# A change to a kernel

A Trainium2 kernel in raw Bass. Each change is traced through the code before it is run; then its result is given, and at the end why.

## The inputs

From the reference program:

~~~python
D_MODEL = 1024
BATCH = 1
SEQ = 512
DEPTH = 1
N_MIXERS = 2
N_META = 16
FOX_HEADS = 16
FOX_HEAD_DIM = D_MODEL // FOX_HEADS
FOX_Q_BLOCK = 128
HGRN_EXPAND = 128
HGRN_HEADS = D_MODEL // HGRN_EXPAND
HGRN_DK = HGRN_EXPAND
HGRN_DV = D_MODEL // HGRN_HEADS
HGRN_CHUNK = 64
FFN_HIDDEN = -(-8 * D_MODEL // (3 * 256)) * 256
N_FOX = (DEPTH + N_MIXERS - 1) // N_MIXERS
N_HGRN = DEPTH // N_MIXERS
EPS = 1e-6
CHUNK = 64
D_CONV = D_MODEL
CONV_K = 31
SSM_EXPAND = 2
D_INNER = SSM_EXPAND * D_MODEL
SSM_HEADDIM = 64
SSM_HEADS = D_INNER // SSM_HEADDIM
SSM_GROUPS = 4
SSM_HPG = SSM_HEADS // SSM_GROUPS
SSM_STATE = 128
SSM_CONV_K = 4
N_BRANCHES = 2
IN_GLU = 2 * D_CONV
IN_Z = D_INNER
IN_XBC = D_INNER + 2 * SSM_GROUPS * SSM_STATE
IN_DT = SSM_HEADS
IN_GATE = N_BRANCHES * D_MODEL
D_IN_PROJ = IN_GLU + IN_Z + IN_XBC + IN_DT + IN_GATE
MOE_GROUPS = 8
MOE_EXPERTS_PER_GROUP = 8
N_EXPERTS = MOE_GROUPS * MOE_EXPERTS_PER_GROUP
MOE_TOP_K = 2
D_FF_EXPERT = D_MODEL // 2
def setup_inputs(seed=0):
    out = dict(first_inputs(seed))
    for name, value in second_inputs(seed + 1).items():
        if name != "x":
            out[name + "_2"] = value
    return out
def setup_inputs(seed=0):
    import zlib
    import numpy as np
    out = dict(_drawn_inputs(seed))
    spreads = {}
    factors = {'attn_norm': 6.557,
     'ffn_norm': 3.544,
     'fox_q_norm': 8.0,
     'fox_k_norm': 8.0,
     'b_ada_2': 2.958,
     'norm1_g_2': 7.913,
     'cv_dw_b_2': 8.0,
     'cv_ln_g_2': 8.0,
     'cv_ln_b_2': 8.0,
     'ssm_conv_b_2': 8.0,
     'd_skip_2': 168.803,
     'ssm_norm_g_2': 8.0,
     'norm2_g_2': 6.317,
     'b_grp_2': 8.0,
     'b_er_2': 8.0,
     'final_g_2': 23.86}
    for name, (base, spread) in spreads.items():
        noise = np.random.default_rng([zlib.crc32(name.encode()), seed]).standard_normal(out[name].shape)
        drawn = base * np.exp(spread * noise) if base else spread * noise
        out[name] = jnp.asarray(drawn.astype(out[name].dtype))
    for name, factor in factors.items():
        out[name] = (out[name] * factor).astype(out[name].dtype)
    return out
~~~

## The kernel

This version passes the check below. Parts that the changes do not touch are left out, as marked.

~~~python
from collections import namedtuple
from contextlib import ExitStack
import numpy as np
import concourse.bass as bass
from concourse import mybir
F32 = mybir.dt.float32
U32 = mybir.dt.uint32
I32 = mybir.dt.int32
F32R = mybir.dt.float32r
ALU = mybir.AluOpType
ACT = mybir.ActivationFunctionType
AX = mybir.AxisListType.X
T = 512
NM = 16
L = T + NM
# ... lines 16 to 22 left out
WC = 4096
# ... lines 24 to 30 left out
    out, at = {}, 0
# ... lines 32 to 36 left out
PO, PN = offsets(PARAM_COLS)
# ... lines 38 to 55 left out
class Banks:
    def __init__(self, ps, full, free):
        self.ps, self.full, self.free = ps, full, free
        self.turn, self.count, self.uses = 0, [0] * 8, {}
    def take(self, *key, bank=None, skip=()):
        if bank is None:
            while self.turn % 8 in skip:
                self.turn += 1
            bank = self.turn % 8
# ... lines 65 to 70 left out
class Once:
    def __init__(self, engine):
        self.engine, self.seen = engine, {}
    def wait_ge(self, sem, value):
        if self.seen.get(id(sem), 0) < value:
            self.seen[id(sem)] = value
            self.engine.wait_ge(sem, value)
class Count:
    def __init__(self, sem):
        self.sem, self.n = sem, 0
    def next(self):
        self.n += 1
        return self.sem
# ... lines 84 to 92 left out
    return ((nt - 1) // 2 + (nt > 11),) if nt % 2 == 1 and nt >= 3 else ()
def ada_between(half, nt):
    return (6,) if (half, nt) == (0, 3) else ()
def ada_done(half, nt):
# ... lines 97 to 102 stand in the diff
def state_tiles():
    out = []
    for g in range(4):
# ... lines 106 to 109 left out
def bank_table(ps):
    t = ps.take
    def norm(stage, j, skip=()):
        done = norm_at(stage, j)[0]
        if done is not None:
            for seg in range(2 if done < 8 else 1):
                t("nm", done, seg, skip=skip)
# ... lines 117 to 123 left out
        for nt in range(4 * c, 4 * c + 4):
# ... lines 125 to 131 left out
    for c in range(2):
        t("vm", c)
        for tt in range(4):
            t("v", c, tt)
        held = {ps("v", c, tt).bank for tt in range(4)}
        for kk in range(4):
            norm("v", 4 * c + kk, held)
        t("vs", c)
# ... lines 140 to 150 stand in the diff
            t("tm", m - 2, bank=7)
        if m >= 3 and (m - 3) % 4 == 0:
            t("o", (m - 3) // 4, bank=6)
    ps.turn = 0
    for nt in range(8):
# ... lines 156 to 158 left out
    for half, (k0, nk) in enumerate(HALVES):
        for nt in range(k0, k0 + nk):
# ... lines 161 to 167 left out
        for nt in range(8):
# ... lines 169 to 177 left out
        for what, nt in conv_tiles(q):
# ... lines 179 to 185 left out
    for tt in range(4):
# ... lines 187 to 190 left out
    for nt in range(2, NG):
# ... lines 192 to 201 left out
    for nt in range(8):
# ... lines 203 to 238 left out
    for nt in range(4):
# ... lines 240 to 244 left out
    for nt in range(4, 8):
# ... lines 246 to 249 left out
    for tt in range(4):
        t("lg", tt)
    held = {ps("lg", tt).bank for tt in range(4)}
    for nt in range(2, 8):
        t("mo", nt, skip=held)
        if nt in (5, 6):
# ... lines 256 to 281 left out
def weight_table(a, RG, RR, wf, wdt, sem):
    loads, grans, filled = [], [], [0, 0]
# ... lines 284 to 308 left out
        at = len(grans)
# ... lines 310 to 314 left out
    def tiles(*cols):
        ap = load(*[(1024 * i, (8, 128), wrows(a["w_in"], 0, 8, c, 128)) for i, c in enumerate(cols)])
        for i in range(len(cols)):
            grans.append((len(loads) - 1, ap[:, 1024 * i:1024 * (i + 1)].rearrange("p (k n) -> p k n", k=8)))
# ... lines 319 to 336 left out
        for nt in range(k0, k0 + n, 2):
# ... lines 338 to 347 left out
    at = {"ua": 1024, "ub": 0, "xbc": 6144, "cg": 7200}
    for q in range(4):
        for half in range(2):
# ... lines 351 to 371 left out
    for t, (_, raw) in enumerate(grans):
        _, nk, n = raw.shape
# ... lines 374 to 385 left out
    for nt in range(8):
# ... lines 387 to 389 left out
        for _ in range(3):
# ... lines 391 to 393 left out
        for nt in range(8):
            whole(what, nt)
    for half, (k0, nk) in enumerate(HALVES):
        for nt in range(k0, k0 + nk):
            whole("hg", nt)
            whole("hu", nt)
        for nt in range(8):
# ... lines 401 to 407 left out
    for nt in range(NG):
        whole("eg", nt)
    for nt in range(8, 12):
        whole("xbc", nt)
    for nt in range(8):
# ... lines 413 to 416 left out
        for _ in range(4):
# ... lines 418 to 420 left out
    for nt in range(8):
        whole("mo", nt)
    return out
def build_program(nc, a):
    with ExitStack() as ctx:
        sem = {n: ctx.enter_context(nc.semaphore(n)) for n in DMA_SEMS + SEMS}
        osem = {n: ctx.enter_context(nc.semaphore("o_" + n)) for n in LOOP_SEMS}
        full = [ctx.enter_context(nc.semaphore(f"full{b}")) for b in range(8)]
        free = [ctx.enter_context(nc.semaphore(f"free{b}")) for b in range(8)]
        parts = {}
        for name, off, n in [(f"r{off}", off, n) for off, n in PARTS_AT] + [("ring_r", 32768 + 2 * WC, 2 * WC)]:
            with ExitStack() as under:
                if off:
                    under.enter_context(nc.sbuf_tensor("before_" + name, [128, off], F32))
                parts[name] = under.enter_context(nc.sbuf_tensor(name, [128, n], F32R))
        A = ctx.enter_context(nc.sbuf_tensor("arena", [128, 32768], F32))
        RG = ctx.enter_context(nc.sbuf_tensor("ring", [128, 4 * WC], F32))
        CS = ctx.enter_context(nc.sbuf_tensor("consts_sb", [128, CN], F32))
        PR = ctx.enter_context(nc.sbuf_tensor("params_sb", [128, PN], F32))
        SCR = ctx.enter_context(nc.sbuf_tensor("scr", [128, 1640], F32))
        CBM = ctx.enter_context(nc.sbuf_tensor("cbm", [128, 512], F32))
        ST = ctx.enter_context(nc.sbuf_tensor("stat", [128, 16], F32))
        PS = ctx.enter_context(nc.psum_tensor("ps", [128, 8, 512], F32))
        RR = parts["ring_r"]
        PSF = PS[:, :, :].rearrange("p a b -> p (a b)")
        ps = Banks(PS, full, free)
# ... lines 447 to 453 left out
        def pc(name, k):
            at, _ = PO[name]
            return PR[:, at + k:at + k + 1]
        def view(off, *dims):
            v = A[:, off:off + int(np.prod(dims))]
            if len(dims) == 2:
                v = v.rearrange("p (a b) -> p a b", a=dims[0])
            return v
        def parts_at(off, n):
            return parts[f"r{off}"][:, :].rearrange("p (a b) -> p a b", a=n)
        def cols(x, a_):
            return x.rearrange("p (a b) -> p a b", a=a_)
        ident, ones, bones = C("ident"), C("ones"), C("bones")
        wf = cols(P("wf"), 8)
        loads, grans, GH, GL, ada_load, ssd_load = weight_table(a, RG, RR, wf, cols(P("wdt"), 8), sem)
        gran_done = granule_uses(ps, sem["gr_used"])
        assert len(gran_done) == len(grans)
        last_gran = {ld: t for t, (ld, _) in enumerate(grans)}
        TMP = [SCR[:, 0:528], SCR[:, 528:1056]]
        RST = SCR[:, 1056:1584]
        ACC = [RST, CBM[:, 0:512]]
        MEAN = CBM[:, :]
        SC = SCR[:, 1584:1592]
        MOD = SCR[:, 1592:1640]
        ADAP = view(30080, 1, 512)[:, 0, :]
        hT = view(0, 8, L)
        hnH, hnL = parts_at(4224, 8), parts_at(25984, 8)
# ... lines 481 to 495 stand in the diff
        hidH, hidL = parts_at(12416, 12), parts_at(18560, 12)
        AD, ADS = [A[:, 26752 + 512 * i:27264 + 512 * i] for i in range(2)], A[:, 27776:28288]
        HTM = [A[:, 24704 + 512 * i:25216 + 512 * i] for i in range(4)]
        TF = HTM[2:4]
        x2 = view(28672, 8, T)
        n1H, n1L = parts_at(0, 8), parts_at(4096, 8)
        UW = T + 30
        u_rows, cv = view(8192, 8, UW), view(12528, 8, T)
        cvH, cvL = parts_at(8192, 8), parts_at(12528, 8)
        ymix = view(28672, 8, T)
# ... lines 506 to 542 left out
        at = PO["cvw"][0], PO["wdt"][0]
# ... lines 544 to 547 left out
        XG = [A[:, 1024 * i:1024 * (i + 1)] for i in range(2)]
        XT = [view(2048 + 1024 * i, 8, 128) for i in range(2)]
        H13 = [A[:, 8192 + 512 * i:8192 + 512 * (i + 1)] for i in range(2)]
        YO = [A[:, 9216 + 512 * i:9216 + 512 * (i + 1)] for i in range(2)]
        HT = [view(10240 + 256 * i, 4, 64) for i in range(2)]
        SL = [view(10752 + 256 * i, 4, 64) for i in range(2)]
        EW = [A[:, 12288 + WC * i:12288 + WC * (i + 1)] for i in range(3)]
        OXG, OXT = XG[0][0:BLK, :], view(2048, 8, BLK)
        G2, FG = SCR[:, 0:512], A[:, 11264:12288]
        SS = KEEP[:, 16:20]
# ... lines 558 to 564 stand in the diff
            return x.rearrange("p (h d) -> p h d", d=64)
        def per_head(row, c, g):
            at = c * 32 + 8 * g
            return TK[:, row, at:at + 8].rearrange("p (h d) -> p h d", d=1).broadcast_to([128, 8, 64])
        def pick(n, h, m):
            return C("ident", 0, n)[:, h:h + 1].broadcast_to([n, m])
        n_sums = {"fin": 2}
        sums, n_rows, n_adds = {}, 0, 0
        for name, nk in [("x", 8), ("fn", 8), ("fin", 8), ("ln", 8)] + [(("gn", g), 4) for g in range(4)] + [("n2", 8)]:
            many = n_sums.get(name, 1)
# ... lines 575 to 586 left out
        def released(i):
            if i in last_gran:
                out = [(sem["gr_lo"], last_gran[i] + 1)]
# ... lines 590 to 603 left out
        ring9 = [(RG[:, i * WC:(i + 1) * WC], sem[f"w{i}"]) for i in range(4)] + [(A[:, 12288 + WC * i:12288 + WC * (i + 1)], sem[f"m{i}"]) for i in range(5)]
# ... lines 605 to 623 left out
        XO = Split(oH, oL, lambda k: (sem["o_lo"], k + 1))
        XF = Split(fH, fL, lambda k: lows["fn", k])
        XH = [Split(hidH, hidL, lambda k, k0=k0: (sem["hid_lo"], k0 + k + 1)) for k0, _ in HALVES]
# ... lines 627 to 637 left out
        def pe(e):
            w = Once(e)
            t_next = [0]
            def granule():
                t = t_next[0]
                t_next[0] += 1
                w.wait_ge(sem["gr_lo"], t + 1)
                return t, GH[t], GL[t]
            def tile(out, X, use, k0=0, first=True, last=True, between={}):
                t, wh, wl = granule()
# ... lines 648 to 675 left out
            def filler(out, n):
                for _ in range(n):
                    e.matmul(out, ones[:, 0:64], CS[:, 0:256], start=True, stop=True)
# ... lines 679 to 730 left out
            def head_norm(stage, j):
                i = norm_at(stage, j)[0]
                if i is not None:
                    if (stage, j) == ("k", 7):
                        fill(3, "nm", i, 0)
                    w.wait_ge(sem["nsq"], i + 1)
                    for seg, (s0, n) in enumerate(SEGL if i < 8 else SEGT):
                        u = ps("nm", i, seg)
                        w.wait_ge(u.free, u.n)
                        e.matmul(u.ap[:, :n], bones, TMP[i % 2][:, s0:s0 + n], start=True, stop=True).then_inc(u.full, 1)
# ... lines 741 to 747 left out
            e.matmul(u.ap[:, 0:NM], ones[0:NM, :], RST[0:NM, T:L], start=True, stop=True).then_inc(u.full, 1)
# ... lines 749 to 768 left out
            for c in range(2):
                ld = grans[9 + 4 * c][0]
                meta(ps("vm", c), ld, RG[:, (ld % 2) * WC:(ld % 2 + 1) * WC].rearrange("p (k n) -> p k n", k=8))
                for kk in range(4):
                    _, wh, wl = granule()
                    for tt in range(4):
# ... lines 775 to 778 left out
                        for k in range(2):
# ... lines 780 to 782 left out
                            m = e.matmul(u.ap, hnH[:, kx, sl], wl[:, k, :], start=False, stop=kx == 7)
# ... lines 784 to 787 left out
                    head_norm("v", 4 * c + kk)
                um, u = ps("vm", c), ps("vs", c)
                w.wait_ge(um.free, um.n + 1)
                w.wait_ge(u.free, u.n)
                e.matmul(u.ap[0:16], C("sel16"), ADAP, start=True, stop=True).then_inc(u.full, 1)
# ... lines 793 to 815 stand in the diff
                w.wait_ge(sem["pnorm"], 2 * m + 2)
# ... lines 817 to 828 stand in the diff
                u = ps("o", i)
                if qt == 0:
                    w.wait_ge(u.free, u.n)
# ... lines 832 to 837 left out
                for j in range(-1, qt + 1):
                    for hh in range(2):
                        h = 2 * i + hh
                        out = u.ap[64 * hh:64 * hh + 64, qt * 128:(qt + 1) * 128]
                        if j < 0:
                            ins = e.matmul(out, vm[:, 64 * h:64 * h + 64], PTM[m % 2][:, hh, :], start=True, stop=False)
                        else:
                            ins = e.matmul(out, v[:, j, 64 * h:64 * h + 64], PT[m % 2][:, hh, j * 128:(j + 1) * 128], start=False, stop=j == qt)
                ins.then_inc(pv_done(m)[0], 1)
            for b in range(8):
                w.wait_ge(free[b], ps.before[b])
# ... lines 849 to 860 stand in the diff
                whole("op", nt, X=XO)
                if nt == 6:
                    ada_columns(0)
# ... lines 864 to 945 left out
            e.matmul(u.ap[:, 0:128], ident[:, 127:128].broadcast_to([128, 128]), TK[:, 1, :], start=True, stop=True).then_inc(u.full, 1)
# ... lines 947 to 1013 left out
            def first_rows(j, half):
# ... lines 1015 to 1018 left out
                _, wh, wl = taken[j]
# ... lines 1020 to 1191 left out
        def act(e):
            w = Once(e)
            t_next = [0]
            def split_to(last):
                while t_next[0] <= min(last, len(grans) - 1):
# ... lines 1197 to 1205 left out
                    e.activation(GH[t], raw, ACT.Copy).then_inc(sem["gr_hi"], 1)
            used = [0]
# ... lines 1208 to 1210 left out
            def evict(dst, u, func, src=None, **how):
                w.wait_ge(u.full, u.n + 1)
                return e.activation(dst, u.ap if src is None else src, func, **how).then_inc(u.free, 1)
            def square_row(name, k, src, n, i=0, gain=1.0):
# ... lines 1215 to 1220 left out
                e.activation(square_of(name, k, i)[:, :n], src, ACT.Square, scale=gain).then_inc(sem["sq"], 1)
# ... lines 1222 to 1227 left out
            def head_norm(stage, j):
                done, new = norm_at(stage, j)
                if done is not None:
                    w.wait_ge(sem["nrm"], done)
                    for seg, (s0, n) in enumerate(SEGL if done < 8 else SEGT):
                        u = ps("nm", done, seg)
                        evict(RST[:, s0:s0 + n], u, ACT.Sqrt, src=u.ap[:, :n], scale=1.0 / 64, bias=C("eps"))
                if new is not None:
                    if new < 8:
                        x, n, u = kT[:, new, :], L, ps("k", new)
                        w.wait_ge(ps("ks", new // 4).free, ps("ks", new // 4).n + 1)
                    else:
                        x, n, u = qT[:, new - 8, :], T, ps("q", new - 8)
                    w.wait_ge(u.free, u.n + 1)
                    e.activation(TMP[new % 2][:, :n], x, ACT.Square).then_inc(sem["nsq"], 1)
# ... lines 1243 to 1249 left out
            for i in range(4):
                e.dma_start(hT[:, 2 * i:2 * i + 2, :], a["xT"][:, 2 * i:2 * i + 2, :]).then_inc(sem[f"in{i}"], 16)
# ... lines 1252 to 1262 left out
            for k in range(8):
                w.wait_ge(sem["hn"], k + 1)
                e.activation(hnH[:, k, :], TMP[k % 2][:, NM:L], ACT.Copy).then_inc(sem["hn_hi"], 1)
# ... lines 1266 to 1285 left out
            for c in range(2):
                split_to(used[0] + 3)
                to_adap(ps("vm", c), ps("vs", c))
                for kk in range(4):
                    next_tile()
                    if kk == 3:
                        for tt in range(4):
                            evict(v[:, tt, c * 512:(c + 1) * 512], ps("v", c, tt), ACT.Copy)
                    head_norm("v", 4 * c + kk)
            for nt in range(8):
# ... lines 1296 to 1306 stand in the diff
                    at = 128 * ((m - 2) % 4 + 1)
                    if m >= 4:
                        w.wait_ge(*pv_done(m - 4))
                    w.wait_ge(u.full, u.n + 1)
                    evict(PT[m % 2][:, :, 0:at], u, ACT.Copy, src=PS[:, 4:6, 0:at])
                    u = ps("tm", m - 2)
                    evict(PTM[m % 2], u, ACT.Copy, src=cols(u.ap[0:NM, 0:256], 2))
# ... lines 1314 to 1327 stand in the diff
            def high_fn(k):
                w.wait_ge(sem["hn"], 8 + k + 1)
                e.activation(fH[:, k, :], TF[k % 2], ACT.Copy).then_inc(sem["hn_hi"], 1)
            for nt in range(8):
                next_tile()
                if nt >= 2:
                    square_after(ps("op", nt - 2), "fn", nt - 2, hT[:, nt - 2, NM:L])
                if nt >= 1:
                    high_fn(nt - 1)
            square_after(ps("op", 6), "fn", 6, hT[:, 6, NM:L])
# ... lines 1338 to 1345 left out
            for half, (k0, nk) in enumerate(HALVES):
                for nt in range(k0, k0 + nk):
# ... lines 1348 to 1356 left out
                    e.activation(hidH[:, nt - k0, :], HTM[nt % 4], ACT.Copy).then_inc(sem["hid_hi"], 1)
# ... lines 1358 to 1426 left out
            root(ps("ln"), "ln", D)
            next_tile()
            for k in range(9):
                if k == 4:
                    next_tile()
                if k < 8:
                    w.wait_ge(sem["cvn"], k + 1)
                    e.activation(cv[:, k, :], cv[:, k, :], ACT.Silu, scale=pc("lng", k), bias=pc("lnb", k)).then_inc(sem["cv_s"], 1)
                if k >= 1:
                    w.wait_ge(sem["cv_s"], k)
                    e.activation(cvH[:, k - 1, :], cv[:, k - 1, :], ACT.Copy).then_inc(sem["cv_hi"], 1)
# ... lines 1438 to 1462 left out
            def pair_a(g, i):
# ... lines 1464 to 1466 left out
                for hh in range(2):
                    for c in range(4):
                        sl, at = slice(c * 128, (c + 1) * 128), c * 32 + 2 * p + hh
                        e.activation(m[:, hh, sl], m[:, hh, sl], ACT.Relu, bias=TK[:, 1, at:at + 1], scale=-1.0).then_inc(sem["mrel"], 1)
                w.wait_ge(sem["mrel"], 8 * p + 8)
                e.activation(m, m, ACT.Exp, scale=-1.0).then_inc(sem["mexp"], 1)
                e.activation(EB[p % 3], EB[p % 3], ACT.Exp).then_inc(sem["mexp"], 1)
            def gate(p):
                if p >= 2:
                    w.wait_ge(sem["yg"], p - 1)
                evict(ZB[p % 2], ps("z", p), ACT.Silu)
# ... lines 1478 to 1586 left out
            for tt in range(4):
                e.activation(n2t[tt].rearrange("t (k p) -> t p k", k=8), h2t[:, tt, :].rearrange("t (p k) -> t p k", k=8), ACT.Identity,
                             scale=ST[:, tt:tt + 1]).then_inc(sem["nrow"], 1)
# ... lines 1590 to 1617 left out
            def block(at, done):
                loop_wait(e, osem["h"], done)
                e.activation(H13[0].rearrange("t (k p) -> t p k", k=4), PS[:, 1, :].rearrange("t (p k) -> t p k", k=4), ACT.Copy).then_inc(osem["hc"], 1)
                loop_wait(e, osem["ht"], done)
                e.activation(SL[0], cols(PS[:, 2, :], 4)[:, :, 0:64], ACT.Silu).then_inc(osem["silu"], 1)
# ... lines 1623 to 1628 left out
            for tt in range(4):
# ... lines 1630 to 1633 left out
                e.activation(SS[:, tt:tt + 1], SS[:, tt:tt + 1], ACT.Sqrt, scale=1.0 / D, bias=C("eps")).then_inc(sem["fc_a"], 1)
# ... lines 1635 to 1637 left out
        def dve(e):
# ... lines 1639 to 1665 left out
            def low(name, k, dst, src, hi, hi_sem, value):
                w.wait_ge(hi_sem, value)
                e.tensor_tensor(dst, src, hi.bitcast(F32), ALU.subtract).then_inc(lows[name, k][0], 1)
            def head_norm(stage, j):
                i = norm_at(stage, j)[0]
                if i is None:
                    return
                k = i < 8
                x, gain, n = (kT[:, i, :], pc("kg", 0), L) if k else (qT[:, i - 8, :], pc("qg", 0), T)
                root_inverse([ps("nm", i, seg) for seg in range(2 if k else 1)], n)
                w.wait_ge(sem["param"], 16)
                e.scalar_tensor_tensor(x, x, gain, RST[:, :n], ALU.mult, ALU.mult).then_inc(sem["nrm"], 1)
# ... lines 1678 to 1720 left out
            e.memset(hnm[:, :, NM:32], 0.0).then_inc(d.next(), 1)
# ... lines 1722 to 1727 left out
            e.reciprocal(ST[0:NM, 4:5], ST[0:NM, 4:5]).then_inc(d.next(), 1)
            last()
            diagonal(ST[:, 0:4])
            e.tensor_scalar(RST[0:NM, T:L], C("ident", 0, NM)[:, 0:NM], ST[0:NM, 4:5], None, ALU.mult).then_inc(sem["dg"], 1)
# ... lines 1732 to 1734 left out
            def low_x(k):
                if k in on_dve["x"]:
                    low("x", k, hnL[:, k, :], TMP[k % 2][:, NM:L], hnH[:, k, :], sem["hn_hi"], k + 1)
            for k in range(8):
                if k >= 2:
                    w.wait_ge(*lows["x", k - 2])
                e.scalar_tensor_tensor(TMP[k % 2][:, NM:L], hT[:, k, NM:L], pc("attn_norm", k), ub.ap, ALU.mult, ALU.mult).then_inc(sem["hn"], 1)
                e.scalar_tensor_tensor(hnm[:, k, 0:NM], hT[:, k, 0:NM], pc("attn_norm", k), um.ap[:, 0:NM], ALU.mult, ALU.mult).then_inc(sem["hnm"], 1)
# ... lines 1743 to 1750 left out
            for c in range(2):
# ... lines 1752 to 1755 left out
                e.tensor_copy(kT[:, 4 * c:4 * c + 4, 0:NM], cols(u.ap[:, 0:64], 4)).then_inc(u.free, 1)
# ... lines 1757 to 1761 left out
            e.scalar_tensor_tensor(FL[:, 1, :], FL[:, 0, :], 0.0, FL[:, 3, :], ALU.min, ALU.subtract).then_inc(d.next(), 1)
            last()
            e.tensor_tensor_scan(cT, C("ones", 0, 16)[:, 0:1].broadcast_to([16, L]), FL[:, 1, :], 0.0, ALU.mult, ALU.subtract).then_inc(sem["cscan"], 1)
            w.wait_ge(sem["cscan"], 1)
            for c in range(2):
                for kk in range(4):
                    head_norm("v", 4 * c + kk)
                u = ps("vs", c)
                w.wait_ge(u.full, u.n + 1)
                e.tensor_copy(vm[:, c * 512:(c + 1) * 512], u.ap[0:16]).then_inc(u.free, 1)
            for nt in range(8):
                head_norm("q", nt)
# ... lines 1774 to 1780 stand in the diff
                    ln = NM + 128 * (qt + 1)
                    if m >= 3:
                        ut = ps("tm", m - 3)
# ... lines 1784 to 1794 stand in the diff
                if m < 32:
                    last()
# ... lines 1797 to 1814 stand in the diff
                if nt >= 2:
                    w.wait_ge(*lows["fn", nt - 2])
                e.tensor_scalar(TF[nt % 2], hT[:, nt, NM:L], pc("ffn_norm", nt), None, ALU.mult).then_inc(sem["hn"], 1)
# ... lines 1818 to 1833 left out
            for half, (k0, nk) in enumerate(HALVES):
# ... lines 1835 to 1850 left out
                for nt in range(8):
# ... lines 1852 to 1855 left out
                    e.tensor_tensor(hT[:, nt, NM:L], hT[:, nt, NM:L], u.ap, ALU.add).then_inc(u.free, 1)
# ... lines 1857 to 1860 left out
                    if half == 1:
                        w.wait_ge(u.free, u.n + 1)
                        e.tensor_scalar(x2[:, nt, :], hT[:, nt, NM:L], pc("final_norm", nt), None, ALU.mult).then_inc(sem["x2"], 1)
# ... lines 1864 to 1876 left out
            def low_n1(k):
                w.wait_ge(sem["n1_hi"], k + 1)
                e.scalar_tensor_tensor(n1L[:, k, :], TMP[k % 2][:, :T], modcol(0, k), n1H[:, k, :].bitcast(F32), ALU.add, ALU.subtract).then_inc(lows["n1", k][0], 1)
# ... lines 1880 to 1960 left out
            for k in range(8):
                e.tensor_tensor(cv[:, k, :], cv[:, k, :], MEAN, ALU.subtract).then_inc(sem["cvc"], 1)
# ... lines 1963 to 1970 left out
            r = factors(ps("ln"), ub, ST[:, 0:4])
            for k in range(10):
# ... lines 1973 to 1977 left out
                if k - 2 in on_dve["ln"]:
                    j = k - 2
                    low("ln", j, cvL[:, j, :], cv[:, j, :], cvH[:, j, :], sem["cv_hi"], j + 1)
# ... lines 1981 to 2050 left out
            def states(g, c):
# ... lines 2052 to 2055 left out
                else:
                    before = ps("st", g, c - 1)
# ... lines 2058 to 2160 left out
            e.tensor_tensor(eg, LG[:, :, 0:8], bc(gmax[:, :, 0:1], 8), ALU.subtract).then_inc(sem["rt_d"], 1)
# ... lines 2162 to 2168 left out
            for tt in range(4):
                e.tensor_reduce(el8[:, tt, :], msel[:, tt, :].rearrange("p (a b) -> p b a", b=8), AX, ALU.add).then_inc(d.next(), 1)
# ... lines 2171 to 2200 left out
            for i, seat in enumerate((tmp1, tmp2)):
                two_back()
                e.tensor_reduce(seat, OHS if i else msel, AX, ALU.add).then_inc(d.next(), 1)
# ... lines 2204 to 2222 left out
            e.scalar_tensor_tensor(YF, u.ap[:, 0:NE], C("half"), EMPTY, ALU.add, ALU.add).then_inc(u.free, 1)
# ... lines 2224 to 2233 left out
            e.tensor_tensor(VV, INC, NB, ALU.subtract).then_inc(d.next(), 1)
# ... lines 2235 to 2238 left out
            e.tensor_reduce(KEEP[:, 24:25], NB, AX, ALU.add).then_inc(sem["kp"], 1)
            vb = cols(VV, 1).broadcast_to([128, 4, 64])
            for i, seat in enumerate((tmp1, tmp2)):
                e.tensor_tensor(msel, OH[i], vb, ALU.mult).then_inc(d.next(), 1)
                last()
                e.tensor_reduce(s1, msel, AX, ALU.add).then_inc(d.next(), 1)
# ... lines 2245 to 2261 left out
            e.tensor_reduce(s1, eg, AX, ALU.add).then_inc(d.next(), 1)
            last()
            e.reciprocal(gp, s1).then_inc(d.next(), 1)
            e.tensor_tensor(eg, emax, bc(emax[:, :, 0:1], 8), ALU.subtract).then_inc(sem["rt_d"], 1)
            w.wait_ge(sem["rt_a"], 2)
            e.tensor_reduce(s1, eg, AX, ALU.add).then_inc(d.next(), 1)
# ... lines 2268 to 2311 left out
            def block(at, done):
                loop_wait(e, osem["xt"], done)
                e.tensor_tensor(OXT, cols(PS[:, 0, :], 8), by_row(SC2, BLK), ALU.mult).then_inc(osem["xtm"], 1)
# ... lines 2315 to 2317 left out
                e.tensor_tensor(HT[0], SL[0], cols(PS[:, 2, :], 4)[:, :, 64:128], ALU.mult).then_inc(osem["mul"], 1)
                loop_wait(e, osem["y"], done)
                e.tensor_tensor(YO[0], PS[:, 3, :], G2, ALU.mult).then_inc(osem["yc"], 1)
# ... lines 2321 to 2327 stand in the diff
            def normed(tt):
                w.wait_ge(sem["fc_a"], 2 * tt + 3)
                e.reciprocal(SS[:, tt:tt + 1], SS[:, tt:tt + 1]).then_inc(d.next(), 1)
# ... lines 2331 to 2339 left out
        def pool(e):
            w = Once(e)
            t_next = [0]
            def split_to(last):
                while t_next[0] <= min(last, len(grans) - 1):
                    t = t_next[0]
                    t_next[0] += 1
                    w.wait_ge(sem["gr_hi"], t + 1)
                    e.tensor_tensor(GL[t], grans[t][1], GH[t].bitcast(F32), ALU.subtract).then_inc(sem["gr_lo"], 1)
            def tiles(n):
                for _ in range(n):
                    used[0] += 1
                    split_to(used[0] + 2)
            used = [0]
            def low(dst, src, hi, hi_sem, value, done):
                w.wait_ge(hi_sem, value)
                e.tensor_tensor(dst, src, hi.bitcast(F32), ALU.subtract).then_inc(done, 1)
            def normed_low(name, nk, dst, src, hi, hi_sem):
                for k in range(nk):
                    if k not in on_dve[name]:
                        low(dst(k), src(k), hi(k), hi_sem, k + 1, lows[name, k][0])
            w.wait_ge(sem["const"], 16)
            for name in ("tok_d", "row0_d", "row1_d"):
                e.dma_start(a[name].rearrange("(p n) o -> p (n o)", p=128), ones[:, 0:OVER * BLK // 128].bitcast(U32)).then_inc(sem["ol"], 16)
# ... lines 2364 to 2370 stand in the diff
                for hh in range(2):
                    x = cols(nck(i)[:, hh, 400:912], 4)
# ... lines 2373 to 2391 stand in the diff
                    low(fL[:, k, :], TF[k % 2], fH[:, k, :], sem["hn_hi"], 8 + k + 1, lows["fn", k][0])
            for k0, nk in HALVES:
                for nt in range(k0, k0 + nk):
                    tiles(2)
                    low(hidL[:, nt - k0, :], HTM[nt % 4], hidH[:, nt - k0, :], sem["hid_hi"], nt + 1, sem["hid_lo"])
                tiles(16)
            tiles(33 + NG + 3)
            for k in range(8):
                if k == 4:
                    tiles(1)
                if k not in on_dve["ln"]:
                    low(cvL[:, k, :], cv[:, k, :], cvH[:, k, :], sem["cv_hi"], k + 1, lows["ln", k][0])
            tiles(8 + 30)
            def low_y(*rows):
                for i in rows:
                    j, k = divmod(i, 8)
                    low(yL[1 - j][:, k, :], (yT, y01)[j][:, k, :], yH[1 - j][:, k, :], sem["y_hi"], i + 1, lows["y", i][0])
# ... lines 2409 to 2413 left out
            for c in range(2):
                tiles(8 if c else 5)
                for j in range(4):
                    nt = 4 * c + j
                    low(mL[:, nt, :], ymix2[:, nt, :], mH[:, nt, :], sem["m_hi"], nt + 1, sem["m_lo"])
# ... lines 2419 to 2462 left out
                e.sem_inc(osem["next"], 1)
            over_blocks(e, over_count(e), block)
        def sp(e):
# ... lines 2466 to 2488 left out
            e.dma_start(dst[:, :, 256:512], src[:, :, 256:512]).then_inc(loads[0].slot, 16)
            def nck_rows(p):
                for at, c0, n in ((0, 0, 400), (400, NM, T)):
# ... lines 2492 to 2507 stand in the diff
                    e.dma_start(dst, src).then_inc(ld.slot, 16)
# ... lines 2509 to 2518 stand in the diff
                ap, s, _ = matrix(what, ex)
                if i < 2:
                    for rs, value in released(len(loads) - 2 + i):
# ... lines 2522 to 2536 left out
                loop_wait(e, osem["next"], done)
# ... lines 2538 to 2549 left out
            e.sem_inc(osem["next"], 1)
            over_blocks(e, n, block)
            e.wait_ge(osem["next"], n + 1)
# ... lines 2553 to 2569 left out
        at, n = CO[name]
# ... lines 2571 to 2591 left out
        at, n = PO[name]
# ... lines 2593 to 2647 left out
~~~

## The check

Each version is built for the chip and then run in the instruction-level simulator with its race detector on. The run must end, and the outputs must be finite and agree with the reference within bounds. A version can fail by a data race, a semaphore race, a deadlock, NaN or inf, wrong values, a read of memory that it has not written, or a refusal by the build. The simulator fills memory that was never written with NaN and refuses most reads of bytes that still belong to an earlier tile.

## Change 1, to the kernel above

~~~diff
--- before.py
+++ after.py
@@ -97,6 +97,11 @@
     return () if nt == 12 else ada_after(nt - 1)
 def ada_out(half, nt):
     return {(0, 0): (5,), (0, 4): (6,), (1, 0): (11,)}.get((half, nt), ())
+GATE_STEPS = (3, 3, 2, 1, 2, 1, 1, 1, 2, 1, 1, 1, 2, 1, 1, 1, 2, 1, 1, 1, 2, 1, 1, 1, 2, 1, 1, 1, 1, 1, 1, 2, 2, 2, 0)
+AHEAD = 2
+def gate_done(m):
+    before, after = sum(GATE_STEPS[:m]), sum(GATE_STEPS[:m + 1])
+    return AHEAD + after // 8 - 1 if after // 8 > before // 8 else None
 def conv_tiles(q):
     out = [(what, nt) for nt in (2 * q, 2 * q + 1) for what in ("ua", "ub")]
     return out + [(what, nt) for what in ("xbc", "cg") for nt in (2 * q, 2 * q + 1)]
@@ -140,11 +145,12 @@
     for nt in range(8):
         t("q", nt)
         norm("q", nt)
-    for nt in range(8):
+    for nt in range(AHEAD):
         t("g", nt)
-        if nt < 2:
-            norm("g", nt)
+        norm("g", nt)
     ps.before = list(ps.count)
+    for nt in range(AHEAD, 8):
+        t("g", nt, bank=3)
     for m in range(32 + 3):
         if 2 <= m < 34:
             t("t", m - 2, bank=4)
@@ -481,15 +487,15 @@
         hnm = cols(CBM[:, 0:256], 8)
         kT, v = view(8448, 8, L), view(13696, 4, D)
         vm = view(31184, 1, D)[0:NM, 0, :]
-        qT, gT = view(17792, 8, T), view(21888, 8, T)
+        qT = view(17792, 8, T)
         oH, oL = parts_at(8448, 8)[:, :, 0:T], parts_at(17792, 8)
         FL = view(30656, 4, L)[0:16]
         cT = FL[:, 0, :]
-        NCK = [view(25984 + 1824 * i, 2, 912) for i in range(2)]
-        NCK0 = cols(RG[:, WC:WC + 1824], 2)
-        PB = [[SCR[:, 0:528], SCR[:, 528:1056]], [SCR[:, 1056:1584], A[:, 4224:4752]], [A[:, 4752:5280], A[:, 5280:5808]]]
-        PT = [view(12672, 2, 512), view(5808, 2, 512)]
-        PTM = [view(6832 + 256 * i, 2, 128)[0:NM] for i in range(2)]
+        NCK = [view(21888 + 1824 * i, 2, 912) for i in range(2)]
+        PB = [cols(SCR[:, 0:1056], 2), view(1056, 2, L), view(0, 2, L)]
+        PT = [view(12672, 2, 512), view(2112, 2, 512)]
+        PTM = [view(3136 + 256 * i, 2, 128)[0:NM] for i in range(2)]
+        GB = [A[:, 3648:4160], A[:, 32240:32752], SCR[:, 1056:1568]]
         NMX, SUM = CBM[:, 256:320], CBM[:, 320:384]
         fH, fL = parts_at(4224, 8), parts_at(28672, 8)
         RB = A[:, 8320:8832]
@@ -558,7 +564,9 @@
         Y = [[A[:, 12288 + 2048 * tt + 1024 * i:12288 + 2048 * tt + 1024 * (i + 1)] for i in range(2)] for tt in range(4)]
         OUT = [A[:, 20480 + 1024 * tt:20480 + 1024 * (tt + 1)] for tt in range(4)]
         def nck(p):
-            return NCK[p % 2] if p else NCK0
+            return NCK[p % 2]
+        def gate_rows(i):
+            return GB[i % 3]
         def modcol(j, k):
             return MOD[:, 8 * j + k:8 * j + k + 1]
         def by8(x):
@@ -793,23 +801,40 @@
             for nt in range(8):
                 whole("q", nt, X=XN)
                 head_norm("q", nt)
-            for nt in range(8):
+            for nt in range(AHEAD):
                 whole("g", nt, X=XN)
-                if nt < 2:
-                    head_norm("g", nt)
+                head_norm("g", nt)
+            gate = {"nt": AHEAD, "k": 0}
+            def gate_steps(n):
+                for _ in range(n):
+                    nt, k = gate["nt"], gate["k"]
+                    u = ps("g", nt)
+                    if k == 0:
+                        gate["w"] = granule()
+                        w.wait_ge(u.free, u.n)
+                    _, wh, wl = gate["w"]
+                    e.matmul(u.ap, wh[:, k, :], hnH[:, k, :], start=k == 0, stop=False)
+                    e.matmul(u.ap, wh[:, k, :], hnL[:, k, :], start=False, stop=False)
+                    ins = e.matmul(u.ap, wl[:, k, :], hnH[:, k, :], start=False, stop=k == 7)
+                    if k == 7:
+                        ins.then_inc(u.full, 1)
+                    gate["nt"], gate["k"] = (nt + 1, 0) if k == 7 else (nt, k + 1)
             def scores(m):
                 i, qt = divmod(m, 4)
                 ln = NM + 128 * (qt + 1)
                 n = min(ln, 512)
                 w.wait_ge(sem["sdone"], m)
                 w.wait_ge(sem["nrm"], 8 + i + 1)
-                for hh in range(2):
-                    r = slice(64 * hh, 64 * hh + 64)
-                    ins = e.matmul(PS[:, 2 * hh, 0:n], qT[r, i, qt * 128:(qt + 1) * 128], kT[r, i, 0:n], start=True, stop=True)
+                q = [qT[64 * hh:64 * hh + 64, i, qt * 128:(qt + 1) * 128] for hh in range(2)]
+                k = [kT[64 * hh:64 * hh + 64, i, :] for hh in range(2)]
                 if ln > 512:
+                    e.matmul(PS[:, 2, 0:NM], q[0], k[0][:, 512:ln], start=True, stop=True)
+                    e.matmul(PS[:, 1, 0:n], q[1], k[1][:, 0:n], start=True, stop=True)
+                    e.matmul(PS[:, 0, 0:n], q[0], k[0][:, 0:n], start=True, stop=True)
+                    ins = e.matmul(PS[:, 2, NM:2 * NM], q[1], k[1][:, 512:ln], start=True, stop=True)
+                else:
                     for hh in range(2):
-                        r = slice(64 * hh, 64 * hh + 64)
-                        ins = e.matmul(PS[:, 2 * hh + 1, 0:ln - 512], qT[r, i, qt * 128:(qt + 1) * 128], kT[r, i, 512:ln], start=True, stop=True)
+                        ins = e.matmul(PS[:, hh, 0:n], q[hh], k[hh][:, 0:n], start=True, stop=True)
                 ins.then_inc(sem["qk"], 1)
             def transposes(m):
                 u = ps("t", m)
@@ -817,12 +842,12 @@
                 w.wait_ge(u.free, u.n)
                 for hh in range(2):
                     for j in range(m % 4 + 1):
-                        ins = e.transpose(PS[:, 4 + hh, j * 128:(j + 1) * 128], PB[m % 3][hh][:, NM + 128 * j:NM + 128 * (j + 1)], ident)
+                        ins = e.transpose(PS[:, 4 + hh, j * 128:(j + 1) * 128], PB[m % 3][:, hh, NM + 128 * j:NM + 128 * (j + 1)], ident)
                 ins.then_inc(u.full, 1)
                 u = ps("tm", m)
                 w.wait_ge(u.free, u.n)
                 for hh in range(2):
-                    ins = e.transpose(u.ap[0:NM, hh * 128:(hh + 1) * 128], PB[m % 3][hh][:, 0:NM], ident)
+                    ins = e.transpose(u.ap[0:NM, hh * 128:(hh + 1) * 128], PB[m % 3][:, hh, 0:NM], ident)
                 ins.then_inc(u.full, 1)
             def values(m):
                 i, qt = divmod(m, 4)
@@ -849,12 +874,11 @@
             for m in range(32 + 3):
                 if m < 32:
                     scores(m)
-                    if m < 8:
-                        filler(PS[64:128, 7, 0:256], (2, 0, 0, 1)[m % 4] + {2: 2, 7: 3}.get(m, 0))
-                else:
-                    filler(PS[64:128, 7, 0:256], (5, 2, 0)[m - 32])
+                n = GATE_STEPS[m]
+                gate_steps(n - n // 2)
                 if 2 <= m < 34:
                     transposes(m - 2)
+                gate_steps(n // 2)
                 if m >= 3:
                     values(m - 3)
             for nt in range(8):
@@ -1296,11 +1320,15 @@
                 next_tile()
                 evict(qT[:, nt, :], ps("q", nt), ACT.Copy)
                 head_norm("q", nt)
-            for nt in range(8):
+            def gate(nt):
                 next_tile()
-                evict(gT[:, nt, :], ps("g", nt), ACT.Sigmoid)
-                if nt < 2:
-                    head_norm("g", nt)
+                if nt >= 3:
+                    w.wait_ge(sem["o_lo"], nt - 2)
+                evict(gate_rows(nt), ps("g", nt), ACT.Tanh, scale=0.5)
+            w.wait_ge(sem["cscan"], 1)
+            for nt in range(AHEAD):
+                head_norm("g", nt)
+                gate(nt)
             for m in range(32 + 3):
                 if 2 <= m < 34:
                     u = ps("t", m - 2)
@@ -1314,14 +1342,18 @@
                 if m < 32:
                     ln = NM + 128 * (m % 4 + 1)
                     for hh in range(2):
-                        pb, n = PB[m % 3][hh][:, :ln], 2 * m + hh
+                        pb, n = PB[m % 3][:, hh, :ln], 2 * m + hh
                         w.wait_ge(sem["pmax"], n + 1)
                         e.activation(pb, pb, ACT.Exp, bias=NMX[:, n:n + 1], accum_out=SUM[:, n:n + 1]).then_inc(sem["pexp"], 1)
                 if m >= 3 and (m - 3) % 4 == 3:
                     i = (m - 3) // 4
                     u = ps("o", i)
                     w.wait_ge(u.free, u.n + 1)
-                    e.activation(oH[:, i, :], gT[:, i, :], ACT.Copy).then_inc(sem["o_hi"], 1)
+                    e.activation(oH[:, i, :], gate_rows(i), ACT.Copy).then_inc(sem["o_hi"], 1)
+                if gate_done(m) is not None:
+                    if m == 2:
+                        w.wait_ge(sem["nrm"], 16)
+                    gate(gate_done(m))
             def square_after(u, name, k, src):
                 w.wait_ge(u.free, u.n + 1)
                 square_row(name, k, src, T)
@@ -1774,7 +1806,6 @@
             for nt in range(2):
                 head_norm("g", nt)
             w.wait_ge(sem["nrm"], 16)
-            w.wait_ge(ps("g", 7).full, ps("g", 7).n + 1)
             for m in range(32 + 3):
                 if m < 32:
                     i, qt = divmod(m, 4)
@@ -1784,11 +1815,13 @@
                         w.wait_ge(ut.full, ut.n + 1)
                     w.wait_ge(sem["nckm"], i + 1)
                     w.wait_ge(sem["qk"], m + 1)
-                    for hh in range(2):
-                        pb, lf, at = PB[m % 3][hh], nck(i)[:, hh, :], 1024 * hh
-                        e.tensor_tensor(pb[:, 0:ln - 128], PSF[:, at:at + ln - 128], lf[:, 0:ln - 128], ALU.add).then_inc(d.next(), 1)
-                        ins = e.tensor_tensor(pb[:, ln - 128:ln], PSF[:, at + ln - 128:at + ln], lf[:, 400 + 128 * qt:528 + 128 * qt], ALU.add)
-                        ins.then_inc(sem["sdone"] if hh else d.next(), 1)
+                    pb, lf, c, n = PB[m % 3], nck(i), 400 + 128 * qt, min(ln, 512)
+                    e.tensor_tensor(pb[:, :, 0:ln - 128], PS[:, 0:2, 0:ln - 128], lf[:, :, 0:ln - 128], ALU.add).then_inc(d.next(), 1)
+                    ins = e.tensor_tensor(pb[:, :, ln - 128:n], PS[:, 0:2, ln - 128:n], lf[:, :, c:c + n - ln + 128], ALU.add)
+                    if ln > 512:
+                        ins.then_inc(d.next(), 1)
+                        ins = e.tensor_tensor(pb[:, :, n:ln], cols(PS[:, 2, 0:2 * NM], 2), lf[:, :, c + n - ln + 128:c + 128], ALU.add)
+                    ins.then_inc(sem["sdone"], 1)
                 if 1 <= m < 33:
                     w.wait_ge(sem["pexp"], 2 * m)
                     e.reciprocal(SUM[:, 2 * m - 2:2 * m], SUM[:, 2 * m - 2:2 * m]).then_inc(sem["prec"], 1)
@@ -1797,18 +1830,19 @@
                     w.wait_ge(sem["sdone"], m + 1)
                     for hh in range(2):
                         n = 2 * m + hh
-                        e.tensor_reduce(NMX[:, n:n + 1], PB[m % 3][hh][:, :ln], AX, ALU.max, negate=True).then_inc(sem["pmax"], 1)
+                        e.tensor_reduce(NMX[:, n:n + 1], PB[m % 3][:, hh, :ln], AX, ALU.max, negate=True).then_inc(sem["pmax"], 1)
                 if m >= 3 and (m - 3) % 4 == 3:
                     i = (m - 3) // 4
                     u, ug = ps("o", i), ps("g", i)
                     w.wait_ge(ug.free, ug.n + 1)
                     w.wait_ge(u.full, u.n + 1)
-                    e.tensor_tensor(gT[:, i, :], u.ap, gT[:, i, :], ALU.mult).then_inc(u.free, 1)
+                    e.scalar_tensor_tensor(gate_rows(i), gate_rows(i), 1.0, u.ap, ALU.add, ALU.mult).then_inc(u.free, 1)
             def low_fn(k):
                 if k in on_dve["fn"]:
                     low("fn", k, fL[:, k, :], TF[k % 2], fH[:, k, :], sem["hn_hi"], 8 + k + 1)
             for nt in range(8):
                 u = ps("op", nt)
+                w.wait_ge(sem[f"in{nt // 2}"], 16 + 16)
                 w.wait_ge(u.full, u.n + 1)
                 e.tensor_tensor(hT[:, nt, NM:L], hT[:, nt, NM:L], u.ap, ALU.add).then_inc(u.free, 1)
                 w.wait_ge(u.free, u.n + 1)
@@ -2321,7 +2355,7 @@
             over_blocks(e, over_count(e), block)
             def total(tt):
                 y0, y1 = Y[tt]
-                w.wait_ge(sem[f"in{tt}"], 16 + 32)
+                w.wait_ge(sem[f"in{tt}"], 16 + 16 + 32)
                 e.scalar_tensor_tensor(y0, y0, KEEP[:, tt:tt + 1], h2t[:, tt, :], ALU.mult, ALU.add).then_inc(d.next(), 1)
                 last()
                 e.scalar_tensor_tensor(y0, y1, KEEP[:, 4 + tt:5 + tt], y0, ALU.mult, ALU.add).then_inc(sem["fc_d"], 1)
@@ -2364,7 +2398,7 @@
             split_to(1)
             normed_low("x", 8, lambda k: hnL[:, k, :], lambda k: TMP[k % 2][:, NM:L], lambda k: hnH[:, k, :], sem["hn_hi"])
             split_to(3)
-            tiles(8 + 1 + 8 + 8 + 5)
+            tiles(8 + 1 + 8 + 8)
             mask = cols(C("cmask"), 1).broadcast_to([128, 4, 128])
             def masked(i):
                 w.wait_ge(sem[f"nck{i % 2}"], 32 * (i // 2 + 1))
@@ -2373,19 +2407,32 @@
                     ins = e.tensor_tensor(x, x, mask, ALU.add)
                 ins.then_inc(sem["nckm"], 1)
             masked(0)
-            tiles(3)
+            masked(1)
+            tiles(AHEAD)
+            def low_half(half):
+                t, k = t_next[0], slice(4 * half, 4 * half + 4)
+                w.wait_ge(sem["gr_hi"], t + 1)
+                ins = e.tensor_tensor(GL[t][:, k, :], grans[t][1][:, k, :], GH[t].bitcast(F32)[:, k, :], ALU.subtract)
+                if half:
+                    ins.then_inc(sem["gr_lo"], 1)
+                    t_next[0] += 1
+                    used[0] += 1
             for m in range(32 + 3):
                 if 1 <= m < 33:
                     ln = NM + 128 * ((m - 1) % 4 + 1)
                     w.wait_ge(sem["prec"], m)
                     for hh in range(2):
-                        pb, n = PB[(m - 1) % 3][hh][:, :ln], 2 * (m - 1) + hh
-                        e.tensor_scalar(pb, pb, SUM[:, n:n + 1], 1.0, ALU.mult, ALU.mult).then_inc(sem["pnorm"], 1)
-                if m % 4 == 1 and m < 29:
+                        pb, n = PB[(m - 1) % 3][:, hh, :ln], 2 * (m - 1) + hh
+                        e.tensor_scalar(pb, pb, SUM[:, n:n + 1], 0.5, ALU.mult, ALU.mult).then_inc(sem["pnorm"], 1)
+                if m % 4 == 1 and 4 < m < 29:
                     masked(m // 4 + 1)
                 if m >= 3 and (m - 3) % 4 == 3:
                     i = (m - 3) // 4
-                    low(oL[:, i, :], gT[:, i, :], oH[:, i, :], sem["o_hi"], i + 1, sem["o_lo"])
+                    low(oL[:, i, :], gate_rows(i), oH[:, i, :], sem["o_hi"], i + 1, sem["o_lo"])
+                for half in range(2):
+                    at = m - 1 - half
+                    if at >= 0 and gate_done(at) is not None:
+                        low_half(half)
             for k in range(8):
                 tiles(1)
                 if k not in on_dve["fn"]:
@@ -2492,16 +2539,13 @@
                     src = a["c_d"].rearrange("(o h) n -> o h n", o=1)[:, 2 * p:2 * p + 2, c0:c0 + n].broadcast_to([128, 2, n])
                     e.dma_start(nck(p)[:, :, at:at + n], src).then_inc(sem[f"nck{p % 2}"], 16)
             for i, ld in enumerate(loads):
+                if i == 9:
+                    for p in range(2, 8):
+                        w.wait_ge(sem["sdone"], 4 * (p - 1))
+                        nck_rows(p)
                 if i >= 2:
                     for s, value in released(i - 2):
                         w.wait_ge(s, value)
-                if i == 9:
-                    w.wait_ge(sem["c_d"], 16)
-                    nck_rows(0)
-                    u = ps("g", 7)
-                    w.wait_ge(u.full, u.n + 1)
-                    nck_rows(1)
-                    w.wait_ge(sem["sdone"], 4)
                 if any(i == at for at, _ in ada_load.values()):
                     w.wait_ge(loads[i - 1].slot, loads[i - 1].value)
                 for dst, src in ld.parts if i else ():
@@ -2509,10 +2553,16 @@
                 if i == 5:
                     w.wait_ge(sem["cscan"], 1)
                     e.dma_start(a["c_d"], cT).then_inc(sem["c_d"], 16)
+                    w.wait_ge(sem["c_d"], 16)
+                    nck_rows(0)
+                    nck_rows(1)
                 if i == 9:
-                    for p in range(2, 8):
-                        w.wait_ge(sem["sdone"], 4 * (p - 1))
-                        nck_rows(p)
+                    u = ps("o", 7)
+                    w.wait_ge(u.full, u.n + 1)
+                    for j in range(4):
+                        if j >= 2:
+                            w.wait_ge(sem["o_lo"], 5 + j)
+                        e.dma_start(hT[:, 2 * j:2 * j + 2, :], a["xT"][:, 2 * j:2 * j + 2, :]).then_inc(sem[f"in{j}"], 16)
                 for p in pairs_after.get(i, ()):
                     spread(p)
             for i, (what, ex) in enumerate(use_order):
~~~

### Trace

1. Hunks in order.
- Tables: `GATE_STEPS`, `AHEAD = 2`, `gate_done`.
- Banks: g0 and g1 rotate; g2..g7 are fixed on bank 3; `ps.before` is taken after g1.
- Memory: `gT` is gone; `NCK` moves to 21888; `PB`, `PT[1]`, `PTM` and `GB[0]` move into `hT`; `GB[1]` sits at 32240 and `GB[2]` on `RST`.
- PE: gate matmuls interleave with attention; scores use banks 0-2; fillers are gone.
- ACT: Tanh gates run inside the loop.
- DVE: adds cover both heads; the gate becomes `(tanh + 1) * u`; the g7 wait is dropped; an `in` wait of 32 is added, and `total` waits for 64.
- Pool: masks come earlier, normalisation uses 0.5, and `low_half` is new.
- SP: nck DMAs are reordered and `hT` is reloaded.

2. Gate schedule. `GATE_STEPS` has 35 entries: 9, six groups of 5, then 5, 2, 2, 0, which sum to 48 = 6*8. Running sums reach 8, 16, 24, 32, 40, 48 at m = 2, 8, 15, 21, 28, 33, so `gate_done` gives gates 2..7 there. The output of pair i is consumed at m = 4i+6: 14, 18, 22, 26, 30, 34 for pairs 2..7. Each gate comes first, the tightest being 33 before 34.

3. Does a `GB` slot get overwritten early? `gate(nt)` waits `o_lo >= nt - 2`. Gate 3 (m=8) needs 1, produced at Pool m=6; gate 5 (m=21) needs 3, from m=14; gate 7 (m=33) needs 5, from m=22. The Pool read is the last reader, since it waits `o_hi`. Neither a cycle nor a race arises.

4. First writes into the new homes.
- `GB[1]` 32240..32752 is row 3 of `FL`, last read before the scan; ACT waits `cscan` 1. `vm` ends at 32208.
- `GB[2]` overlays `RST`; `if m == 2: w.wait_ge(sem["nrm"], 16)` stands before gate 2, its first writer.
- `PB[2]` 0..1056, `PB[1]` 1056..2112, `PT[1]` 2112..3136, `PTM` 3136..3648 and `GB[0]` 3648..4160 are disjoint, all inside `hT` (0..4224), whose norm reads precede the q projections.
- `hnH` 4224..8320 and `hnL` 25984..30080 must now live until g7. The old PB and NCK tenants have moved off; `NCK` covers 21888..25536, after `qT` ends at 21888. `fH`, `fL` and `TF` are written only after an op tile, hence after the gates on PE.

5. Reload of `hT`. SP waits the full of o7, which PE raises after its last `values`, so PB, PT and PTM reads are over. j=0 covers PB[2], j=1 PB[1], j=2 PT[1] and 32 columns of PTM[0], j=3 the rest with `GB[0]`. `GB[0]` last holds gate 6, freed at `o_lo` 7; j=3 waits 8. DVE waits `in{nt//2}` at 32 before adding. The Trainium skill says the full 16 per DMA means landed, and the first 16 was consumed long before. `total` then needs 16+16+32, as the diff has it.

6. Scores at qt=3: ln=528. Bank 2 gets 0:16 from row tile 0, bank 1 from row tile 64, bank 0 from tile 0, bank 2 16:32 from tile 64. Can two row tiles write bank 2 at once? The skill's PSUM page warns that this collides. Two 512-column matmuls stand between, and matmuls complete in program order, so the 16-column one is over before the last begins. Its `start=True` clears bits, not the data at 0:16.

7. DVE slices. qt=3: 0:400 with lf 0:400; 400:512 with lf 784:896; 512:528 with lf 896:912. qt=0: 0:16, then 16:144 with lf 400:528. Shapes match as [128, 2, n], with one PSUM input each. `sdone` rises once per m on the last add; earlier adds feed `d`, which `last()` awaits before the max. PB reuse waits `tm(m-3)` full. Arithmetic: 0.5*P times (1+tanh(g/2)) equals P*sigmoid(g).

8. Granules: k 0-7, f 8, v 9-16, q 17-24, g 25-32, op 33-40. Pool `tiles` reaches used=27, split to 29 (g4). ACT's `next_tile` body is left out; its pairing with `split_to(used[0] + 3)` suggests the same lookahead. Pool splits 30 at m=3/4, 31 at m=9/10, 32 at m=16/17, 33 at m=22/23, 34 at m=29/30. PE needs g5 (30) after m=15, g6 (31) from m=21, g7 (32) from m=28. All come in time.

9. Last trip of `low_half`: at=33 gives half 0 at m=34, but half 1 would need m=35, outside the range. Is granule 35 left half split? `t_next` stays 35 and used stays 32; the following `tiles(1)` makes used 33 and calls `split_to(35)`, which recomputes the whole granule and raises `gr_lo` to 36. Half 0 is written twice by Pool with equal bytes, each core keeping its own partitions; readers wait for the second write. No count is off.

10. Does SP hang? At i=5 it waits `cscan` and `c_d`, then sends nck 0 and 1; `masked(0)` and `masked(1)` need those. Load 8 waits `released(6)`, granule 28, split before the loop. At i=9, nck p=2..7 wait sdone 4..24 and come before `released(7)`, which needs granule 32 (Pool m=17). `masked(2)` at Pool m=5 needs nck0 at 64, sent after sdone 4. Masks run at m=5,9,...,25 for pairs 2..7, and DVE needs pair 2 at m=8. Load 9 holds op4, first wanted by ACT in the op loop. Later loads wait for o7, which depends on none of them. No cycle.

11. PE and ACT cycle check. PE m=3 starts g3 on bank 3 and waits g2's eviction, done by ACT at the end of m=2; that needs exp of m=2, hence qk 3, already issued. At m=8, ACT's PT write needs `pv_done(4)`, from PE m=7. At m=33 g7 finishes after `transposes(31)`, ACT evicts it, and DVE m=34 proceeds. In the prologue ACT runs `head_norm` before the gate; PE issues g0 then nm, and granule 25 was split during q.

12. The riskiest new access is the reload over `hT`, closed by the o7 full wait plus `o_lo` 7 and 8. What remains open is the double Pool write in step 9 and the hidden `granule_uses`, `whole` and ada-load lines. No printed line yields a fault, so the forecast is a pass.

Verdict before the run: it passes the check (chance of passing: 77 in 100).

### Result

The version failed with a data race.

~~~text
PsumBankConflict: PSUM bank conflict (core 0): PE WRITE(ps) and the earlier PE WRITE(ps) both use PSUM bank 2, partitions 0-31, and nothing orders them: the earlier instruction is PE instruction #792 and engine PE is only synchronized with PE instructions through #781. PSUM collision: two Tensor Engine matmuls from different row tiles (stationary operands at SBUF partitions 0 and 64, tiling mode 64x128) write the same PSUM bank quadrant (partitions 0-127 and 0-127) without ordering. The PE array runs different row tiles of one tiling mode concurrently; on trn2 this is NRT error 1004 (PSUM_COLLISION) at 4 or more fp32 columns per matmul and silently wrong sums at 1-2 columns.
Prior Instruction I-1677 :  PE Matmult wait:S[sdone]>=3 out=[dt.float32@ps_set+1024:[[4096, 128], [1, 16]]] in=[dt.float32@arena_set+8960:[[32768, 64], [1, 16]], dt.float32@arena_set+18176:[[32768, 64], [1, 128]]] start_tensor_calc=True stop_tensor_calc=True tile_size=(64, 128) tile_position=(0, 0) 
Current Instruction I-1680 :  PE Matmult out=[dt.float32@ps_set+1040:[[4096, 128], [1, 16]]] in=[dt.float32@arena_set+2106112:[[32768, 64], [1, 16]], dt.float32@arena_set+2115328:[[32768, 64], [1, 128]]] start_tensor_calc=True stop_tensor_calc=True tile_size=(64, 128) tile_position=(64, 0)  update:S[qk]++1
~~~

## Trying a fix

The message names two PE writes to PSUM bank 2: I-1677 at `ps_set+1024`, tile position (0, 0), and I-1680 at `ps_set+1040`, tile position (64, 0). Its wait `sdone>=3` makes this m=3, where ln is 528. The added line writing `PS[:, 2, NM:2 * NM]` puts head 1's tail beside head 0's; the old code used banks 1 and 3. Step 6 took the two 512-column matmuls between them for an order, but different row tiles run concurrently and the detector found no synchronization. A repair can use separate banks, or a completed wait or an explicit drain between the two writes. Banks 0, 1, 3, 4, 5, 6 and 7 all have work, so the first tail raises `qk` and PE waits for it. The DVE count must include each extra rise, one per m with m % 4 == 3. The other score banks keep one row tile each.

~~~diff
--- before.py
+++ after.py
@@ -829,7 +829,8 @@
                 k = [kT[64 * hh:64 * hh + 64, i, :] for hh in range(2)]
                 if ln > 512:
-                    e.matmul(PS[:, 2, 0:NM], q[0], k[0][:, 512:ln], start=True, stop=True)
+                    e.matmul(PS[:, 2, 0:NM], q[0], k[0][:, 512:ln], start=True, stop=True).then_inc(sem["qk"], 1)
                     e.matmul(PS[:, 1, 0:n], q[1], k[1][:, 0:n], start=True, stop=True)
                     e.matmul(PS[:, 0, 0:n], q[0], k[0][:, 0:n], start=True, stop=True)
+                    w.wait_ge(sem["qk"], m + 1 + m // 4)
                     ins = e.matmul(PS[:, 2, NM:2 * NM], q[1], k[1][:, 512:ln], start=True, stop=True)
                 else:
@@ -1815,5 +1816,5 @@
                         w.wait_ge(ut.full, ut.n + 1)
                     w.wait_ge(sem["nckm"], i + 1)
-                    w.wait_ge(sem["qk"], m + 1)
+                    w.wait_ge(sem["qk"], m + 1 + (m + 1) // 4)
                     pb, lf, c, n = PB[m % 3], nck(i), 400 + 128 * qt, min(ln, 512)
                     e.tensor_tensor(pb[:, :, 0:ln - 128], PS[:, 0:2, 0:ln - 128], lf[:, :, 0:ln - 128], ALU.add).then_inc(d.next(), 1)
~~~

At m=3 the first tail lifts `qk` to 4, PE waits for 4, and the last matmul makes 5, which DVE awaits; at m=7 the values are 9, 9 and 10. Later increments follow `sdone`, hence the DVE wait, so no count races, and PE waits only on an issued matmul. The risk is a left-out user of `qk`, or a fault after m=3 in the reload or the half-split granule of step 9. Neither shows in printed lines. Chance of passing: 77 in 100.

The patched version failed with a data race.

~~~text
RaceCondition: Single-core race (core 0)
WRITE(ring_r) without proper synchronization with prior op WRITE(ring_r) which is Pool instruction #140, but this WRITE is only synchronized with Pool instructions through #138.
Prior Instruction I-16380 :  PL TensorTensor wait:S[gr_hi]>=36 out=[dt.float32r@ring_r_set+7168:[[8192, 128], [1, 512]]] in=[dt.float32@ring_set+256:[[16384, 128], [512, 4], [1, 128]], dt.float32@ring_r_set+6144:[[8192, 128], [1, 512]]] op=AluOpType.subtract 
Current Instruction I-16381 :  PL TensorTensor out=[dt.float32r@ring_r_set+7168:[[8192, 128], [1, 1024]]] in=[dt.float32@ring_set+256:[[16384, 128], [512, 8], [1, 128]], dt.float32@ring_r_set+6144:[[8192, 128], [1, 1024]]] op=AluOpType.subtract  update:S[gr_lo]++1
~~~

### A second try, on top of the first

The first fault is gone: the run passes the bank 2 pair, and a second fault that it hid now shows. I-16380, Pool instruction #140, waits `gr_hi>=36` and writes half a granule at `ring_r_set+7168`, count 512. I-16381 writes 1024 from the same address with no wait between. That is step 9's last trip: `gate_done(33)` is 7, so half 0 of granule 35 runs at m=34, half 1 would need m=35, and the range ends. `t_next` stays 35, so `tiles(1)` writes the whole granule over half 0. Step 9 saw this and called it harmless; equal bytes do not order the writes. The repair must supply the missing half once. One `low_half(1)` after the loop does so, on columns that half 0 leaves alone, as for granules 30 to 34.

~~~diff
--- before.py
+++ after.py
@@ -2435,4 +2435,5 @@
                     if at >= 0 and gate_done(at) is not None:
                         low_half(half)
+            low_half(1)
             for k in range(8):
                 tiles(1)
~~~

The call raises `gr_lo` to 36, `t_next` to 36 and `used` to 33, the count the old code had before the op loop. The next `tiles(1)` then starts at granule 36, so nothing is written twice. ACT likely splits granule 36 at its first op tile, as before the change. The remaining risk is the `hT` reload and its waits, which printed lines seem to close, and counts in left-out lines. Chance of passing: 83 in 100.

The patched version passed the check.

The run confirms both patches together: the check reports no race. The first patch alone did not pass, and no version was run on a chip. It cures both faults. It gives up one overlap: at qt=3 the last score matmul waits for the first. No printed place needs the same mending. The first forecast's "Neither shows in printed lines" is false for step 9: the loop's range and `low_half` are printed. ACT's split of granule 36 was a guess at left-out lines.

## Why change 1 failed

The rule comes from the PSUM page of the Trainium skill: matmuls from different row tiles of one tiling mode must not write one bank quadrant unless software orders them, disjoint columns included. In the earlier kernel, hh chose banks 0/1 or 2/3, so row tiles never shared one.

Chip harm from the pair is unclear: the page measured error 1004 for such pairs, but here the last matmul follows a 512-column matmul on its own row tile, which likely leaves the first one finished. Not run.

The second fault's rule comes from the checker: two Pool writes of the same bytes need a wait that covers the first one's completion, or an explicit drain, between them. Before the change, only `split_to` wrote granules, each whole and once. On a chip each core finishes its share of one instruction before it starts the next, and both writes start at the same partition, so wrong bytes there are unlikely. Not run.

The trace in hindsight. Step 6 went wrong. It asked the right question about bank 2, then closed it with "matmuls complete in program order, so the 16-column one is over before the last begins". Order of completion does not say that one matmul ends before a later one begins. The tensor engine page has row tiles running concurrently, with starts about 4 ns apart. The printed slices `64 * hh:64 * hh + 64` and the two writes to bank 2 showed the row tiles, and the first `then_inc` after them is on the last matmul only.

Step 8 is off by one: the sums reach 32 at m=21 and 40 at m=28, so g6 starts at m=22 and g7 at m=29. The granules are still in time.

Step 9 found the half-split granule and let it pass, but the second run reported its double write as a race. Its "No count is off" is false too. Pool enters the loop with `used` at 27 and adds one for each finished second half, so five of the six gates leave it at 32 where the eight gate tiles should make 33. From there on `split_to(used[0] + 2)` reaches one granule less far ahead. The patched version's `low_half(1)` after the loop mends both.

Step 1 also says that `PB` moves into `hT`, but `PB[0]` stays in `SCR`; only `PB[1]` and `PB[2]` move. The closing forecast of a pass was wrong twice, and both faults stood in printed lines.

To carry over. When a change packs matmul outputs from operands in different row tiles of one tiling mode (here at start partitions 0 and 64) into one PSUM bank quadrant, look for a semaphore wait or an explicit drain between them; program order and intervening matmuls do not satisfy the checker. When work is cut into halves over loop trips, check that the last trip finishes the last half.
